# A change to a kernel

A Trainium2 kernel in raw Bass for eight cores. Each change is traced through the code before it is run; then its result is given, and at the end why.

## The inputs

From the reference program:

~~~python
D_MODEL = 1024
BATCH = 2
SEQ = 8192
DEPTH = 1
HEAD_DIM = 128
ATT_HEADS = 4
DILATED_PAIRS = ((128, 1), (512, 4), (2048, 16))
N_DIL_GROUPS = len(DILATED_PAIRS)
Q_W = N_DIL_GROUPS * ATT_HEADS * HEAD_DIM
KV_W = ATT_HEADS * HEAD_DIM
POOL_WINDOWS = (2, 4, 8, 16)
N_POOL_GROUPS = len(POOL_WINDOWS)
POOL_GROUP_DIM = 128
POOL_W = N_POOL_GROUPS * POOL_GROUP_DIM
MIX_W = KV_W + POOL_W
IN_W = Q_W + 2 * KV_W + POOL_W
BLOCK = 128
ROT_DIM = HEAD_DIM // 4
ROT_HALF = ROT_DIM // 2
ROPE_THETA = 500000.0
N_MEM = 256
X_HEADS = 4
X_W = X_HEADS * HEAD_DIM
D_FF = ((8 * D_MODEL // 3 + 255) // 256) * 256
EPS = 1e-6
NEG_INF = -1e30
kernel_name = "hybrid_pool_dilated_attn_block"
def setup_inputs(seed: int = 0) -> dict:
    key = jax.random.key(seed)
    ks = jax.random.split(key, 24)
    f32 = jnp.float32
    def w(k, shape, fan_in):
        return jax.random.normal(k, shape, f32) * (fan_in ** -0.5)
    def gain(k, shape):
        return 1.0 + 0.02 * jax.random.normal(k, shape, f32)
    x = jax.random.normal(ks[0], (BATCH, SEQ, D_MODEL), f32)
    mem = jax.random.normal(ks[1], (BATCH, N_MEM, D_MODEL), f32)
    offset = jax.random.randint(ks[2], (BATCH, 1), 0, 4096, dtype=jnp.int32)
    positions = jnp.arange(SEQ, dtype=jnp.int32)[None, :] + offset
    return {
        "x": x,
        "mem": mem,
        "positions": positions,
        "mix_norm_g": gain(ks[3], (DEPTH, D_MODEL)),
        "w_in": w(ks[4], (DEPTH, D_MODEL, IN_W), D_MODEL),
        "q_norm_g": gain(ks[5], (DEPTH, HEAD_DIM)),
        "k_norm_g": gain(ks[6], (DEPTH, HEAD_DIM)),
        "pool_w": w(ks[7], (DEPTH, N_POOL_GROUPS, POOL_GROUP_DIM, POOL_GROUP_DIM), POOL_GROUP_DIM),
        "pool_scale": gain(ks[8], (DEPTH, POOL_W)),
        "w_out": w(ks[9], (DEPTH, MIX_W, D_MODEL), MIX_W),
        "cross_norm_g": gain(ks[10], (DEPTH, D_MODEL)),
        "mem_norm_g": gain(ks[11], (DEPTH, D_MODEL)),
        "w_cq": w(ks[12], (DEPTH, D_MODEL, X_W), D_MODEL),
        "w_ckv": w(ks[13], (DEPTH, D_MODEL, 2 * X_W), D_MODEL),
        "cq_norm_g": gain(ks[14], (DEPTH, HEAD_DIM)),
        "ck_norm_g": gain(ks[15], (DEPTH, HEAD_DIM)),
        "w_co": w(ks[16], (DEPTH, X_W, D_MODEL), X_W),
        "ffn_norm_g": gain(ks[17], (DEPTH, D_MODEL)),
        "w_gate_up": w(ks[18], (DEPTH, D_MODEL, 2 * D_FF), D_MODEL),
        "w_down": w(ks[19], (DEPTH, D_FF, D_MODEL), D_FF),
    }
~~~

## The kernel

This version passes the check below. Parts that the changes do not touch are left out, as marked.

~~~python
import contextlib
import numpy as np
import concourse.bass as bass
import concourse.mybir as mybir
from concourse.bass_utils import run_bass_kernel_spmd
F32 = mybir.dt.float32
BF16 = mybir.dt.bfloat16
I32 = mybir.dt.int32
AF = mybir.ActivationFunctionType
ALU = mybir.AluOpType
N_CORES = 8
TOK = 2048
HALO = 2048
D = 1024
# ... lines 15 to 20 left out
C_QG, C_KG = 36, 37
NCOL = 38
SC = float(128.0 ** -0.5)
EPSV = 1e-6
# ... lines 25 to 27 left out
UNITS = [(_T, "k") for _T in range(4)] + [(_T, "v") for _T in range(4)]
for _T in range(4, 32):
    if _T < 16:
        UNITS += [(_T, "k"), (_T, "v")]
    else:
        UNITS += [(_T, "v"), (_T, "q0"), (_T, "q1"), (_T, "q2"), (_T, "k")]
        if _T == 16:
            UNITS += [(15, "u"), (16, "u")]
        elif _T < 28:
            UNITS += [(_T, "u")]
        elif _T == 31:
            UNITS += [(t, "u") for t in range(28, 32)]
NU = len(UNITS)
UNIT = numbered(UNITS)
QK = numbered([u for u in UNITS if u[1] not in "uv"])
UU = numbered([u for u in UNITS if u[1] == "u"])
PAIRS = []
W_SCALED = {8: 4, 9: 5, 10: 6, 11: 7, 12: 8, 13: 9, 14: 10, 15: 11}
for _T in range(32):
    PAIRS += [(_T, ("k",))] if _T < 16 else [(_T, ("q0", "q1")), (_T, ("q2", "k"))]
PAIR = numbered(PAIRS)
PAIR_OF = {(T, ws[-1]): (T, ws) for T, ws in PAIRS}
SLOTS = NU + 5
# ... lines 51 to 74 left out
    return 2 + sum(1 for v in NORM_SLOT.values() if v < k)
def gu_buffer(j):
    return {0: 0, 1: 2}.get(j, 1 - j % 2)
def gu_loads(j):
    return sum(1 for i in range(j + 1) if gu_buffer(i) == gu_buffer(j))
def x_place(T):
    return 4096 * ((T // 4 + 2) % 3) + 1024 * (T % 4) if T < 16 else 2048 * ((T // 2 - 8) % 3) + 1024 * (T % 2)
def pool_bank(T):
    return {30: 4, 31: 5}.get(T, 7)
def v_buffer(T):
    return T % 8 if T < 16 else T % 4
def v_stores(i, T=32):
    return 16 * sum(1 for t in range(T) if v_buffer(t) == i)
def turned_lag(T):
    return 6 if T < 31 else 5
def last_reader_of_x(T):
    return max(n for (t, _), n in UNIT.items() if t == T)
def scaled_counts(n):
    return (2 * (n + 1), 2 * (n + 1), 0) if n < 4 else (2 * (n + 1), 8 + n - 3, n - 3)
def build_program():
# ... lines 95 to 97 left out
    xn_d = dt("xn", [16, 128, 1024], F32)
# ... lines 99 to 118 left out
    with es:
        arena = es.enter_context(nc.sbuf_tensor("arena", [128, ARENA_BYTES // 4], F32))
        psall = es.enter_context(nc.psum_tensor("psall", [128, 8 * 512], F32))
        psb = [psall[:, i * 512:(i + 1) * 512] for i in range(8)]
# ... lines 123 to 133 left out
        def ap2(v, p0, npart, col0, dims):
            pstride = v.ap[0][0]
            return bass.AP(v.tensor, v.offset + p0 * pstride + col0, [[pstride, npart]] + [list(d) for d in dims])
        cols = view(0, NCOL, F32)
        ident = view(256, 128, BF16)
# ... lines 139 to 149 left out
        QT = [[view(SLAB[h] + 8 * KB + g * 4 * KB, 2048, BF16) for g in range(3)] for h in range(4)]
        wch = [view(108 * KB + c * 8 * KB, 4096, BF16) for c in range(6)]
        xb = view(156 * KB, 3 * 4096, BF16)
        xrow = [view(172 * KB + i * 4 * KB, 1024, F32) for i in range(2)]
        Z = 181 * KB + 256
        qs = [view(Z + i * 2 * KB, 1024, BF16) for i in range(3)]
        rt1 = [view(Z + 6 * KB + i * 2 * KB, 256, F32) for i in range(2)]
        rt2 = [view(Z + 7 * KB + i * 2 * KB, 256, F32) for i in range(2)]
        vst = [view(Z + 10 * KB + i * KB, 512, BF16) for i in range(4)]
        ust = [view(Z + 14 * KB + i * KB, 512, BF16) for i in range(3)]
        vst += [view(Z + (14 + i) * KB, 512, BF16) for i in range(4)]
        dst = [view(Z + 17 * KB + i * KB, 512, BF16) for i in range(2)]
        sqb1 = [view(Z + 19 * KB + i * KB, 512, BF16) for i in range(2)]
# ... lines 163 to 213 left out
        def col(i):
            return cols[:, i:i + 1]
        def xs(T, kc):
            return xb[:, x_place(T) + kc * 128:x_place(T) + kc * 128 + 128]
        S0, RR, EP, SQ, RQ = 0, 32, 64, 96, 160
        def st(base, i, n=1):
            return stat[:, base + i:base + i + n]
# ... lines 221 to 223 left out
        l_row = [sem(f"l_row{i}") for i in range(2)]
        l_wst = [sem(f"l_wst{i}") for i in range(4)]
        l_cols, l_tab, l_gain, l_ident = [sem("l_" + n) for n in ("cols", "tab", "gain", "ident")]
# ... lines 227 to 237 left out
        s_unit, s_gram, s_tr, s_conv, s_pmm = [sem("s_" + n) for n in ("unit", "gram", "tr", "conv", "pmm")]
        s_wA, s_wD, s_wP = [sem("s_w" + n) for n in "ADP"]
        s_init, s_ang, s_trig, s_poolw = [sem("s_" + n) for n in ("init", "ang", "trig", "poolw")]
        s_ms = sem("s_ms")
        s_s0, s_ep, s_rrl, s_rr = [sem("s_" + n) for n in ("s0", "ep", "rrl", "rr")]
        s_sq, s_red, s_rql, s_rq, s_qs, s_rope, s_ropet = [sem("s_" + n) for n in ("sq", "red", "rql", "rq", "qs", "rope", "ropet")]
        s_vst, s_ust, s_dst, s_pooled = [sem("s_" + n) for n in ("vst", "ust", "dst", "pooled")]
        s_trA, s_trD = sem("s_trA"), sem("s_trD")
        s_S, s_exp, s_pt, s_pv, s_rdl, s_rd, s_fin = [sem("s_" + n) for n in ("S", "exp", "pt", "pv", "rdl", "rd", "fin")]
# ... lines 247 to 253 left out
        def s_items(h, r4, g):
# ... lines 255 to 273 left out
            else:
                for k in [1, 3, 5, 7, 9, 11, 13, 15, 2, 4, 6, 8, 10, 12, 14, 0, 16]:
# ... lines 276 to 279 left out
                    elif k == 0:
                        pc = 512 + 448
                    elif k == 16:
# ... lines 283 to 286 left out
                    out.append((pc, 4 * n, kt[:, c0:c0 + 128],
                                ap2(QT[h][0], 0, 128, r4 * 128 + i0, [[512, 4], [1, n]]),
                                v1[vi][:, k * 128:(k + 1) * 128], (i0, [[128, 4], [1, n]])))
            return out
        def den_items(pt, g):
            if g == 2:
                return [(ap2(pt, 0, 128, hf * 128, [[256, 4], [1, 128]]), 0, [[1, 512]]) for hf in range(2)]
# ... lines 294 to 298 left out
        GU = [(half, fg, fl, t2) for half in range(2) for fg in range(11)
              for fl, t2 in ([(0, 0), (1, 0), (0, 1), (1, 1)] if fg == 0 else [(0, 0), (0, 1), (1, 0), (1, 1)])]
        DN = [(half, og, ol, t2) for half in range(2) for og in range(4) for ol in range(2) for t2 in range(2)]
        def pe_program(pe):
            def unit(s):
                T, what = UNITS[s]
                c = W_COL[what]
                bank = s % 6
                if s >= 6:
                    T5, what5 = UNITS[s - 6]
                    if what5 == "v":
                        pe.wait_ge(s_vst, T5 + 1)
                    elif what5 == "u":
                        pe.wait_ge(s_ust, UU[(T5, what5)])
                    else:
                        pe.wait_ge(s_qs, QK[(T5, what5)])
                pe.wait_ge(l_x[X_OF[T]], 16)
                n0 = 2 * W_ORDER.index(c)
                new = UNITS.index(next(u for u in UNITS if u[1] == what)) == s
                for kc in range(8):
# ... lines 319 to 323 left out
                    elif new and kc % 4 == 0:
# ... lines 325 to 328 left out
                    ins = pe.matmul(psb[bank], lhsT=xs(T, kc), rhs=wch[c][:, kc * 512:(kc + 1) * 512],
                                    start=kc == 0, stop=kc == 7)
                ins.then_inc(s_unit, 1)
            def gram(T):
                pe.wait_ge(l_x[X_OF[T]], 16)
                if T > 0:
                    pe.wait_ge(s_s0, T)
                for kc in range(8):
                    ins = pe.matmul(psb[7][:, 0:128], lhsT=xs(T, kc), rhs=xs(T, kc), start=kc == 0, stop=kc == 7)
                ins.then_inc(s_gram, 1)
            def turn(p):
                T, whats = PAIRS[p]
# ... lines 341 to 352 stand in the diff
                if first:
                    pe.wait_ge(l_bm, 16)
# ... lines 355 to 361 stand in the diff
                    pe.wait_ge(s_qs, len(QK))
                else:
                    pe.wait_ge(s_ust, UU[(28, "u")])
                bank = psb[pool_bank(T)]
                un, up = ust[T % 3], ust[(T - 1) % 3]
                for g in range(4):
                    b0 = (512 if first else 0) + g * 128
                    pe.matmul(bank[:, g * 128:(g + 1) * 128], lhsT=un[:, g * 128:(g + 1) * 128], rhs=Bm[:, b0:b0 + 128],
                              start=True, stop=False)
                    ins = pe.matmul(ap2(bank, 0, 128, g * 128, [[8, 16]]), lhsT=up[:, g * 128:(g + 1) * 128],
                                    rhs=Bedge[:, g * 16:(g + 1) * 16], start=False, stop=not first)
                    if first:
                        ins = pe.matmul(ap2(bank, 0, 128, g * 128, [[8, 16]]), lhsT=un[:, g * 128:(g + 1) * 128],
                                        rhs=Bedge[:, 64 + g * 16:64 + (g + 1) * 16], start=False, stop=True)
                ins.then_inc(s_conv, 1)
            def pmm(T):
# ... lines 378 to 380 left out
                for g in range(4):
                    ins = pe.matmul(psb[pool_bank(T)][:, g * 128:(g + 1) * 128], lhsT=poolw[:, g * 128:(g + 1) * 128],
                                    rhs=dst[T % 2][:, g * 128:(g + 1) * 128], start=True, stop=True)
                ins.then_inc(s_pmm, 1)
            def slot_rest(s):
                for back in (5, 3, 2):
                    if not 0 <= s - back < NU:
                        continue
                    u = UNITS[s - back]
                    if back == 5 and u in PAIR_OF:
                        turn(PAIR[PAIR_OF[u]] - 1)
                    if back == 3 and u[1] == "u" and u[0] >= 16:
                        pmm(u[0])
                    if back == 2 and u[1] == "u" and u[0] >= 16:
                        conv(u[0])
            seen = -1
            for s in range(NU):
# ... lines 398 to 404 stand in the diff
            def S_stage(u):
                h, r4, g = ATT[u]
                b0 = 2 * (u % 2)
                if u >= 2:
                    pe.wait_ge(s_exp, u - 1)
                if u == 0:
                    pe.wait_ge(s_vst, 32)
                    pe.wait_ge(s_qs, len(QK))
                    pe.wait_ge(s_trA, 16)
                    pe.wait_ge(s_trD, 32)
                if u <= 1:
                    pe.wait_ge(s_ust, UU[(30 + u, "u")])
                for (pc, n, kst, qmv, _, _) in s_items(h, r4, g):
                    b = b0 + pc // 512
                    ins = pe.matmul(psb[b][:, pc % 512: pc % 512 + n], lhsT=kst, rhs=qmv, start=True, stop=True)
                ins.then_inc(s_S, 1)
            def PV_stage(u):
                h, r4, g = ATT[u]
# ... lines 423 to 428 left out
                if g == 2 and c >= 2:
                    pe.wait_ge(s_fin, c - 1)
# ... lines 431 to 434 left out
                for n_, (pc, n, _, _, vt, (oc, od)) in enumerate(its):
                    pe.matmul(ap2(psb[nb_], 0, 128, oc, od), lhsT=vt, rhs=pt[:, pc:pc + n],
                              start=first and n_ == 0, stop=g == 0 and n_ == len(its) - 1)
                dens = den_items(pt, g)
                for n_, (mv, oc, od) in enumerate(dens):
                    ins = pe.matmul(ap2(psb[db_], 0, 128, oc, od), lhsT=ones, rhs=mv, start=first and n_ == 0,
                                    stop=g == 0 and n_ == len(dens) - 1)
                ins.then_inc(s_pv, 1)
# ... lines 443 to 449 left out
            def sum_bank(u):
                x = SUM[u] - 1
                if x < 2:
                    pe.wait_ge(s_exp, NA)
                else:
                    pe.wait_ge(s_sum, x - 1)
# ... lines 456 to 463 stand in the diff
                    src = attnT[:, kc * TOK + tb * 512: kc * TOK + tb * 512 + 512] if kc < 4 else \
                        pooled[:, (kc - 4) * TOK + tb * 512:(kc - 4) * TOK + tb * 512 + 512]
                    ins = pe.matmul(bank, lhsT=wout[:, kc * 1024 + oc * 128: kc * 1024 + oc * 128 + 128], rhs=src,
                                    start=kc == 0, stop=kc == 7)
                ins.then_inc(s_op, 1)
            def cross_out(tb, oc):
                bank = sum_bank(("c", tb, oc))
# ... lines 471 to 474 left out
                for kc in range(4):
                    ins = pe.matmul(bank, lhsT=wco[:, kc * 1024 + oc * 128: kc * 1024 + oc * 128 + 128],
                                    rhs=oc_[tb % 2][:, kc * 512:(kc + 1) * 512], start=kc == 0, stop=kc == 3)
                ins.then_inc(s_co, 1)
            def norm_sums(name, dens, n=512):
                i = NORM[name]
                bank = psb[6] if name == ("f", 3) else psb[7]
                if name == "mem":
                    pe.wait_ge(s_fin, 16)
# ... lines 484 to 489 left out
                for kc in range(8):
                    pe.wait_ge(s_nsq, 8 * i + kc + 1)
                    pe.matmul(bank[:, 0:n], lhsT=ones, rhs=rsq[kc][:, 0:n], start=kc == 0, stop=kc == 7).then_inc(s_nmm, 1)
            def mem_key(hh):
# ... lines 494 to 497 left out
                for kc in range(8):
                    if hh == 0 and kc % 4 == 0:
                        pe.wait_ge(l_wckv[kc // 4], 16)
                    ins = pe.matmul(psb[2 + hh % 2][:, 0:256], lhsT=wckv[:, kc * 1024 + hh * 128: kc * 1024 + hh * 128 + 128],
                                    rhs=memn[:, kc * 256:(kc + 1) * 256], start=kc == 0, stop=kc == 7)
                ins.then_inc(s_mk, 1)
# ... lines 504 to 508 left out
            def mem_value(mt):
                for kc in range(8):
                    ins = pe.matmul(psb[4 + mt], lhsT=memn[:, kc * 256 + mt * 128: kc * 256 + mt * 128 + 128],
                                    rhs=wckv[:, kc * 1024 + 512: kc * 1024 + 1024], start=kc == 0, stop=kc == 7)
                ins.then_inc(s_mv, 1)
            def query(k):
# ... lines 515 to 522 left out
                for kc in range(8):
                    ins = pe.matmul(psb[2 + k % 2], lhsT=wcq[:, kc * 512 + hh * 128: kc * 512 + hh * 128 + 128],
                                    rhs=hn[tb % 2][:, kc * 512:(kc + 1) * 512], start=kc == 0, stop=kc == 7)
                ins.then_inc(s_cq, 1)
# ... lines 527 to 596 left out
            for half in range(2):
                for n, (hf, fg, fl, t2) in enumerate(GU):
                    if hf != half:
                        continue
                    if fl == 0 and t2 == 0:
                        pe.wait_ge(l_wgu[gu_buffer(11 * half + fg)], 16 * gu_loads(11 * half + fg))
# ... lines 603 to 606 left out
                    if fg == 0 and fl == 0:
                        pe.wait_ge(s_nrm, 8 * (NORM[("f", 2 * half + t2)] + 1))
# ... lines 609 to 611 left out
                    for kc in range(8):
                        ins = pe.matmul(psb[2 + (2 * n) % 4], lhsT=w[:, kc * 512 + fl * 128: kc * 512 + fl * 128 + 128],
                                        rhs=hnh[:, kc * 1024 + t2 * 512: kc * 1024 + t2 * 512 + 512], start=kc == 0, stop=kc == 7)
                    ins.then_inc(s_g, 1)
# ... lines 616 to 621 left out
                    for kc in range(8):
                        ins = pe.matmul(psb[3 + (2 * n) % 4], lhsT=w[:, kc * 512 + 256 + fl * 128: kc * 512 + 256 + fl * 128 + 128],
                                        rhs=hnh[:, kc * 1024 + t2 * 512: kc * 1024 + t2 * 512 + 512], start=kc == 0, stop=kc == 7)
                    ins.then_inc(s_u, 1)
# ... lines 626 to 632 left out
                for on, (hf, og, ol, t2) in enumerate(DN):
# ... lines 634 to 638 left out
                    if on % 16 == 0:
                        pe.wait_ge(s_act, 44 * (half + 1))
# ... lines 641 to 644 left out
                    for f in range(22):
                        ins = pe.matmul(psb[on % 2], lhsT=wdn[m % 2][:, f * 256 + ol * 128: f * 256 + ol * 128 + 128],
                                        rhs=actv[f][:, t2 * 512:(t2 + 1) * 512], start=f == 0, stop=f == 21)
                    ins.then_inc(s_dn, 1)
        def turned_wait(pe, p):
            T, whats = PAIRS[p]
            if T < 16:
                pe.wait_ge(s_trD, p + 1)
            elif whats[0] == "q0":
                pe.wait_ge(s_trD, T + 1)
            else:
                pe.wait_ge(s_trA, T - 15)
        def act_program(act):
# ... lines 658 to 661 left out
            act.activation(out=ap2(SS, 0, 128, 16, ss3), in_=a3, func=AF.Sin)
            act.activation(out=ap2(SS, 0, 128, 0, ss3), in_=a3, func=AF.Sin, scale=-1.0)
            act.wait_ge(s_ang, 2)
            act.activation(out=cosT, in_=ang2, func=AF.Sin).then_inc(s_trig, 1)
            def scale_w(n, ks):
# ... lines 667 to 669 left out
                for k in ks:
                    kc = hf * 4 + k
                    act.activation(out=wch[c][:, kc * 512:(kc + 1) * 512], in_=wst[n % 4][:, k * 512:(k + 1) * 512],
                                   func=AF.Copy, scale=col(C_MIX + kc)).then_inc(s_wA, 1)
# ... lines 674 to 681 left out
                    act.wait_ge(s_wP, nP)
                act.dma_start(out=wst[n % 4], in_=w_in_d[c, hf]).then_inc(l_wst[n % 4], 16)
            def row_rms(T):
                i = T % 4
# ... lines 686 to 705 stand in the diff
                if n > 2:
                    act.wait_ge(s_red, n - 2)
                act.activation(out=sqb1[(n - 1) % 2], in_=psb[(UNIT[u] - 1) % 6], func=AF.Square).then_inc(s_sq, 1)
            def inverse(p):
                T, whats = PAIRS[p]
                a = st(RQ, (p % 4) * 8, 4 * len(whats))
                act.wait_ge(s_red, QK[(T, whats[-1])])
                act.wait_ge(s_ep, T + 1)
                act.activation(out=a, in_=st(SQ, (p % 4) * 8, 4 * len(whats)), func=AF.Ln, bias=st(EP, T % 4)).then_inc(s_rql, 1)
                act.wait_ge(s_rql, p + 1)
                act.activation(out=a, in_=a, func=AF.Exp, scale=-0.5).then_inc(s_rq, 1)
            def turned(p):
# ... lines 718 to 721 left out
                pb = psb[6].bitcast(BF16)
                act.activation(out=ap2(QT[0][2], 0, 128, 8 * (T - 16), [[10 * KB, 4], [128, 16], [1, 8]]),
                               in_=ap2(pb, 0, 128, 0, [[128, 4], [1, 16], [16, 8]]), func=AF.Copy, scale=col(C_QG))
                act.activation(out=ap2(KT[0], 0, 128, T * 128, [[10 * KB, 4], [1, 128]]),
                               in_=ap2(pb, 0, 128, 512, [[128, 4], [1, 128]]), func=AF.Copy, scale=col(C_KG)).then_inc(s_trA, 1)
            def evict(u):
                T, what = u
                act.wait_ge(s_unit, UNIT[u])
                act.wait_ge(s_rr, T + 1)
                if what == "v":
                    if T >= 8:
                        act.wait_ge(l_vst[v_buffer(T)], v_stores(v_buffer(T), T))
                    act.activation(out=vst[v_buffer(T)], in_=psb[(UNIT[u] - 1) % 6], func=AF.Copy,
                                   scale=st(RR, T % 4)).then_inc(s_vst, 1)
                else:
                    if T >= 18:
                        act.wait_ge(s_conv, min(T - 17, 16))
                    if T < 18:
                        act.wait_ge(l_vst[4 + T % 3], 32)
                    act.activation(out=ust[T % 3], in_=psb[(UNIT[u] - 1) % 6], func=AF.Copy,
                                   scale=st(RR, T % 4)).then_inc(s_ust, 1)
            def pool_in(T):
                act.wait_ge(s_conv, T - 15)
                if T >= 18:
                    act.wait_ge(s_pmm, T - 17)
                if T == 16:
                    act.wait_ge(l_vst[7], 32)
                act.activation(out=dst[T % 2], in_=psb[pool_bank(T)], func=AF.Copy).then_inc(s_dst, 1)
            def pool_out(T):
# ... lines 751 to 754 left out
                act.activation(out=ap2(pooled, 0, 128, (T - 16) * 8, [[2048, 4], [128, 16], [1, 8]]),
                               in_=ap2(psb[pool_bank(T)], 0, 128, 0, [[128, 4], [8, 16], [1, 8]]), func=AF.Copy).then_inc(s_pooled, 1)
            def unit_at(s):
                return UNITS[s] if 0 <= s < NU else None
            def slot_rest(s):
                u = unit_at(s - 1)
                if u is not None and u[1] in "uv":
                    evict(u)
                elif u is not None:
                    square(u)
                for back in (6, 5):
                    w = unit_at(s - back)
                    if w in PAIR_OF and back == turned_lag(w[0]):
                        turned(PAIR[PAIR_OF[w]] - 1)
                for late, lag in ((0, 4), (1, 3)):
                    w = unit_at(s - lag)
                    if w is not None and w[1] == "u" and w[0] >= 16 and (w[0] >= 28) == bool(late):
                        pool_out(w[0])
                for late, lag in ((0, 3), (1, 2)):
                    w = unit_at(s - lag)
                    if w is not None and w[1] == "u" and w[0] >= 16 and (w[0] >= 28) == bool(late):
                        pool_in(w[0])
                if u in PAIR_OF:
                    inverse(PAIR[PAIR_OF[u]] - 1)
            seen = -1
            for s in range(NU):
                T = max(t for t, _ in UNITS[:s + 1])
# ... lines 782 to 789 stand in the diff
                if UNITS[s] == (3, "k"):
                    scale_w(2, (1, 3))
                    scale_w(3, (1, 3))
                if UNITS[s][1] == "k" and T in (4, 5):
                    load_w(2 * T - 4)
                    load_w(2 * T - 3)
                if UNITS[s][1] == "k" and T in (9, 10, 11, 12):
                    load_w(T - 1)
                if s + 1 < NU and UNITS[s][1] == "v" and T < 16:
                    if T in W_SCALED:
                        scale_w(W_SCALED[T], (0, 2))
            def den_inverse(c):
                if c == 0:
                    act.wait_ge(s_unit, NU)
                if c >= 2:
                    act.wait_ge(s_fin, c - 1)
# ... lines 806 to 808 left out
                act.activation(out=rdt[c % 2], in_=rdt[c % 2], func=AF.Exp, scale=-1.0).then_inc(s_rd, 1)
            for u in range(NA):
                if u < 5:
                    slot_rest(NU + u)
                if u < 4:
                    act.wait_ge(s_unit, NU)
# ... lines 815 to 818 left out
                act.activation(out=Pt[u % 4], in_=psall[:, b0 * 512:(b0 + 2) * 512], func=AF.Exp,
                               scale=float(128.0 ** 0.5)).then_inc(s_exp, 1)
# ... lines 821 to 823 left out
            def norm_root(name, n=512):
                i = NORM[name]
                bank = psb[6] if name == ("f", 3) else psb[7]
# ... lines 827 to 830 left out
                if i == 1:
                    act.wait_ge(s_fin, 16)
                act.wait_ge(s_nmm, 8 * (i + 1))
                act.activation(out=rsd[i % 2][:, 0:n], in_=bank[:, 0:n], func=AF.Ln, bias=col(C_EPS), scale=1.0 / D).then_inc(s_rsl, 1)
                act.wait_ge(s_rsl, i + 1)
                act.activation(out=rsd[i % 2][:, 0:n], in_=rsd[i % 2][:, 0:n], func=AF.Exp, scale=-0.5).then_inc(s_rsd, 1)
            def mem_key(hh):
# ... lines 838 to 840 left out
                act.activation(out=msq[hh % 2], in_=psb[2 + hh % 2][:, 0:256], func=AF.Square).then_inc(s_mksq, 1)
            def mem_root(hh):
# ... lines 843 to 845 left out
                act.activation(out=msd[hh % 2], in_=psb[6][:, 0:256], func=AF.Ln, bias=col(C_EPS), scale=1.0 / 128).then_inc(s_mkl, 1)
                act.wait_ge(s_mkl, hh + 1)
                act.activation(out=msd[hh % 2], in_=msd[hh % 2], func=AF.Exp, scale=-0.5).then_inc(s_mkr, 1)
            def den_root(k):
# ... lines 850 to 854 left out
                act.activation(out=rdn[k % 2], in_=rdn[k % 2], func=AF.Exp, scale=-1.0).then_inc(s_crd, 1)
            def query_square(k):
# ... lines 857 to 861 left out
                act.activation(out=sqb[k % 2], in_=psb[2 + k % 2], func=AF.Square).then_inc(s_cqsq, 1)
            def query_root(k):
# ... lines 864 to 866 left out
                act.activation(out=sdr[k % 2], in_=psb[6], func=AF.Ln, bias=col(C_EPS), scale=1.0 / 128).then_inc(s_cql, 1)
                act.wait_ge(s_cql, k + 1)
                act.activation(out=sdr[k % 2], in_=sdr[k % 2], func=AF.Exp, scale=-0.5).then_inc(s_cqr, 1)
# ... lines 870 to 885 left out
            for mt in range(2):
                act.wait_ge(s_mv, mt + 1)
                act.activation(out=vc[:, mt * 512:(mt + 1) * 512], in_=psb[4 + mt], func=AF.Copy).then_inc(s_vc, 1)
# ... lines 889 to 912 left out
        def dve_program(dve):
            dve.memset(ones, 1.0).then_inc(s_init, 1)
            dve.wait_ge(l_cols, 16)
            dve.memset(cols[:, C_EPS:C_EPS + 1], EPSV).then_inc(s_init, 1)
            dve.memset(cols[0:32, C_QG:C_KG + 1], 1.0).then_inc(s_init, 1)
# ... lines 918 to 920 left out
            def chain(ins):
                steps[0] += 1
                ins.then_inc(s_angd, 1)
# ... lines 924 to 941 left out
            def scale_w(n, ks):
                c, hf = W_ORDER[n // 2], n % 2
                dve.wait_ge(l_wst[n % 4], 16 * (n // 4 + 1))
                for k in ks:
                    kc = hf * 4 + k
                    dve.tensor_scalar(out=wch[c][:, kc * 512:(kc + 1) * 512], in0=wst[n % 4][:, k * 512:(k + 1) * 512],
                                      scalar1=col(C_MIX + kc), scalar2=None, op0=ALU.mult).then_inc(s_wD, 1)
# ... lines 949 to 952 left out
            def row_sum(T):
                i = T % 4
                if T == 0:
                    dve.wait_ge(l_ident, 16)
                if T >= 4:
# ... lines 958 to 971 stand in the diff
                T, what = u
                pair = next(p for p in PAIRS if p[0] == T and what in p[1])
                p, j = PAIR[pair] - 1, pair[1].index(what)
                dve.wait_ge(s_sq, n)
                if p >= 4:
                    dve.wait_ge(s_rql, p - 3)
                dve.tensor_reduce(out=st(SQ, (p % 4) * 8 + j * 4, 4), in_=sqb1[(n - 1) % 2].rearrange("p (h d) -> p h d", h=4),
                                  axis=mybir.AxisListType.X, op=ALU.add).then_inc(s_red, 1)
            def normed(p):
                T, whats = PAIRS[p]
                dve.wait_ge(s_rq, p + 1)
                if p >= 3:
                    dve.wait_ge(s_tr, p - 2)
                for j, what in enumerate(whats):
                    bank = (UNIT[(T, what)] - 1) % 6
                    dve.tensor_tensor(out=ap2(qs[p % 3], 0, 128, j * 512, [[128, 4], [1, 128]]),
                                      in0=ap2(psb[bank], 0, 128, 0, [[128, 4], [1, 128]]),
                                      in1=ap2(stat, 0, 128, RQ + (p % 4) * 8 + j * 4, [[1, 4], [0, 128]]), op=ALU.mult).then_inc(s_qs, 1)
            def turned(p):
                T, whats = PAIRS[p]
                if whats[0] == "q2":
                    return
                pb = psb[6].bitcast(BF16)
                if p == 0:
                    dve.wait_ge(s_init, 3)
                if p == 16:
                    dve.wait_ge(s_wA, 24)
                    dve.wait_ge(s_wD, 16)
                    dve.wait_ge(s_wP, 8)
# ... lines 1001 to 1007 stand in the diff
                        ins = dve.tensor_scalar(out=ap2(QT[0][g], 0, 128, 8 * (T - 16), [[10 * KB, 4], [128, 16], [1, 8]]),
                                                in0=ap2(pb, 0, 128, g * 512, [[128, 4], [1, 16], [16, 8]]), scalar1=col(C_QG),
                                                scalar2=None, op0=ALU.mult)
                    ins.then_inc(s_trD, 1)
            def slot_rest(s):
                if 2 <= s < NU + 2 and UNITS[s - 2] in PAIR_OF:
                    normed(PAIR[PAIR_OF[UNITS[s - 2]]] - 1)
                if 1 <= s < NU + 1 and UNITS[s - 1][1] not in "uv":
                    reduce(UNITS[s - 1])
                for back in (6, 5):
                    if 0 <= s - back < NU and UNITS[s - back] in PAIR_OF and back == turned_lag(UNITS[s - back][0]):
                        turned(PAIR[PAIR_OF[UNITS[s - back]]] - 1)
            seen = -1
            for s in range(NU):
                T = max(t for t, _ in UNITS[:s + 1])
# ... lines 1023 to 1026 left out
                if UNITS[s] == (3, "k"):
                    scale_w(2, (0, 2))
                    scale_w(3, (0, 2))
                if UNITS[s][1] == "v" and T < 16:
# ... lines 1031 to 1054 left out
            def finish(c):
                h, r4 = c // 4, c % 4
                if c == 0:
                    dve.wait_ge(s_unit, NU)
                dve.wait_ge(s_rd, c + 1)
                dve.tensor_tensor(out=attnT[:, h * 2048 + r4 * 512:h * 2048 + (r4 + 1) * 512], in0=psb[4 + c % 2], in1=rdt[c % 2],
                                  op=ALU.mult).then_inc(s_fin, 1)
# ... lines 1062 to 1157 left out
            def down(on):
                half, og, ol, t2 = DN[on]
# ... lines 1160 to 1185 left out
        def pool_program(pool):
            def wload(out, in_, s):
                pool.dma_start(out=out, in_=in_, max_dma_last_dim=4096).then_inc(s, 16)
            def load_x(i):
                T0, n = X_LOADS[i]
                o = xb[:, x_place(T0):x_place(T0) + n * 1024].rearrange("p (t c) -> p t c", t=n)
                if 12 <= T0 < 22:
                    pool.wait_ge(s_unit, max(last_reader_of_x(t) for t in range(T0 - 12, T0 - 12 + n)))
                elif T0 >= 22:
                    pool.wait_ge(s_unit, max(last_reader_of_x(t) for t in (T0 - 6, T0 - 5)))
# ... lines 1196 to 1202 left out
            def scale_w(n, ks):
# ... lines 1204 to 1206 left out
                for k in ks:
                    kc = hf * 4 + k
                    pool.tensor_scalar(out=wch[c][:, kc * 512:(kc + 1) * 512], in0=wst[n % 4][:, k * 512:(k + 1) * 512],
                                       scalar1=col(C_MIX + kc), scalar2=None, op0=ALU.mult).then_inc(s_wP, 1)
            def rope(p):
# ... lines 1212 to 1226 left out
                pool.tensor_tensor(out=ap2(tg, 0, 128, 0, wide), in0=ap2(q_, 0, 128, 0, heads), in1=gain, op=ALU.mult).then_inc(s_ropet, 1)
# ... lines 1228 to 1230 left out
                pool.tensor_tensor(out=ap2(t1, 0, 128, 0, t3), in0=ap2(tg, 0, 128, 0, t3), in1=cc, op=ALU.mult).then_inc(s_ropet, 1)
                pool.tensor_tensor(out=ap2(t2, 0, 128, 0, t3), in0=swp, in1=sn, op=ALU.mult).then_inc(s_ropet, 1)
                pool.wait_ge(s_ropet, 3 * p + 3)
                pool.tensor_tensor(out=src, in0=ap2(t1, 0, 128, 0, t3), in1=ap2(t2, 0, 128, 0, t3), op=ALU.add).then_inc(s_rope, 1)
# ... lines 1235 to 1259 left out
            pool.wait_ge(s_unit, NU)
# ... lines 1261 to 1329 left out
            for half in range(2):
                for j in range(11 * half if half else 4, 11 * half + 11):
                    load_gu(j)
                for m in range(4 * half if half else 2, 4 * half + 4):
                    load_dn(m)
        def sp_program(sp):
            def load_w(n):
                c, hf = W_ORDER[n // 2], n % 2
                sp.dma_start(out=wst[n % 4], in_=w_in_d[c, hf]).then_inc(l_wst[n % 4], 16)
            def store_v(T):
                sp.wait_ge(s_vst, T + 1)
# ... lines 1341 to 1351 stand in the diff
            load_w(1)
            sp.wait_ge(l_x[1], 16)
            load_w(2)
            load_w(3)
# ... lines 1356 to 1363 stand in the diff
                if T == 8:
                    sp.wait_ge(s_ang, 2)
                    sp.dma_start(out=psc, in_=psc_d).then_inc(l_psc, 16)
                    sp.dma_start(out=pwf, in_=pw_d).then_inc(l_pwf, 16)
            def load_v(h):
                i = h % 2
                vd = v_dram[h]
                if h == 0:
# ... lines 1372 to 1378 stand in the diff
                    sp.wait_ge(s_unit, NU)
                if h >= 2:
                    sp.wait_ge(s_pv, 12 * (h - 1))
                sp.dma_start(out=v16[i].rearrange("p (a c) -> p a c", a=2),
                             in_=vd.rearrange("(a p r) d -> p a (r d)", a=2, r=16)).then_inc(l_v16[i], 16)
                sp.dma_start(out=v4[i].rearrange("p (a c) -> p a c", a=5),
                             in_=vd[1536:4096].rearrange("(a p r) d -> p a (r d)", a=5, r=4)).then_inc(l_v4[i], 16)
                sp.dma_start(out=v1[i].rearrange("p (a c) -> p a c", a=17),
                             in_=vd[1920:4096].rearrange("(a p) d -> p a d", a=17)).then_inc(l_v1[i], 16)
            def load_h(tb):
                sp.wait_ge(s_S, 12 * min(tb + 2, 4))
                sp.dma_start(out=hT[:, tb * 4096:(tb + 1) * 4096], in_=xr_d[tb]).then_inc(l_h[tb], 16)
# ... lines 1391 to 1396 left out
            sp.wait_ge(s_pv, 36)
            sp.dma_start(out=memf, in_=mem_d).then_inc(l_memf, 16)
            load_h(2)
            load_h(3)
            for on, (half, og, ol, t2) in enumerate(DN):
                oc, tb = og * 2 + ol, half * 2 + t2
                sp.wait_ge(s_ost, on + 1)
                sp.dma_start(out=outT_v[:, oc, tb * 512:(tb + 1) * 512], in_=ost[on % 3]).then_inc(l_ost[on % 3], 16)
            for i in range(3):
                sp.wait_ge(l_ost[i], 16 * len(range(i, 32, 3)))
# ... lines 1407 to 1432 left out
def _tables(first):
# ... lines 1434 to 1438 left out
    for g, w in enumerate((2, 4, 8, 16)):
# ... lines 1440 to 1448 left out
        back = np.arange(96, 128)[:, None] - 128
# ... lines 1450 to 1481 left out
def kernel(x, mem, positions, mix_norm_g, w_in, q_norm_g, k_norm_g, pool_w, pool_scale, w_out,
# ... lines 1483 to 1487 left out
    B, S, _ = x.shape
# ... lines 1489 to 1554 left out
~~~

## The check

Each version is built for the chip and then run in the instruction-level simulator with its race detector on. The run must end, and the outputs must be finite and agree with the reference within bounds. A version can fail by a data race, a semaphore race, a deadlock, NaN or inf, wrong values, a read of memory that it has not written, or a refusal by the build. The simulator fills memory that was never written with NaN and refuses most reads of bytes that still belong to an earlier tile.

## Change 1, to the kernel above

~~~diff
--- before.py
+++ after.py
@@ -341,12 +341,15 @@
                 if p == 0:
                     pe.wait_ge(l_ident, 16)
                 pe.wait_ge(s_rope, p + 1)
-                if p >= 1:
+                if 2 <= p <= 16:
+                    turned_wait(pe, p - 2)
+                if p >= 16:
                     turned_wait(pe, p - 1)
                 pb = psb[6].bitcast(BF16)
+                half = 512 * (p % 2) if p < 16 else 0
                 nh = 4 * len(whats)
                 for h in range(nh):
-                    ins = pe.transpose(out=pb[:, h * 128:(h + 1) * 128], in_=qs[p % 3][:, h * 128:(h + 1) * 128], identity=ident)
+                    ins = pe.transpose(out=pb[:, half + h * 128:half + (h + 1) * 128], in_=qs[p % 3][:, h * 128:(h + 1) * 128], identity=ident)
                 ins.then_inc(s_tr, 1)
             def conv(T):
                 first = T == 16
@@ -355,7 +358,7 @@
                     pe.wait_ge(l_edge, 16)
                 pe.wait_ge(s_ust, UU[(T, "u")])
                 if first:
-                    pe.wait_ge(s_s0, 16)
+                    pe.wait_ge(s_s0, 17)
                 elif T < 30:
                     pe.wait_ge(s_pooled, T - 16)
                 elif T == 30:
@@ -398,7 +401,7 @@
                 T = max(t for t, _ in UNITS[:s + 1])
                 if T > seen:
                     seen = T
-                    if T < 16:
+                    if T < 17:
                         gram(T)
                 unit(s)
                 slot_rest(s)
@@ -456,8 +459,8 @@
                 return psb[x % 2]
             def out_unit(tb, oc):
                 bank = sum_bank(("o", tb, oc))
-                if tb == 0 and oc == 0:
-                    pe.wait_ge(s_fin, 16)
+                if oc == 0:
+                    pe.wait_ge(s_fin, 13 + tb)
                 for kc in range(8):
                     if tb == 0 and oc == 0 and kc % 4 == 0:
                         pe.wait_ge(l_wout[kc // 4], 16)
@@ -686,20 +689,20 @@
                 if T >= 4:
                     act.wait_ge(s_vst, T - 3)
                 act.wait_ge(s_init, 3)
-                if T < 16:
+                if T < 17:
                     act.wait_ge(s_s0, T + 1)
                 else:
-                    act.wait_ge(s_ms, T - 15)
+                    act.wait_ge(s_ms, T - 16)
                 act.activation(out=st(RR, i), in_=st(S0, i), func=AF.Ln, bias=col(C_EPS),
-                               scale=1.0 if T < 16 else 1.0 / D).then_inc(s_rrl, 1)
+                               scale=1.0 if T < 17 else 1.0 / D).then_inc(s_rrl, 1)
                 act.wait_ge(s_rrl, T + 1)
                 act.activation(out=st(RR, i), in_=st(RR, i), func=AF.Exp, scale=-0.5).then_inc(s_rr, 1)
             def row_square(T):
                 i = T % 4
-                act.wait_ge(l_row[T % 2], 16 * ((T - 16) // 2 + 1))
+                act.wait_ge(l_row[(T + 1) % 2], 16 * ((T - 17) // 2 + 1))
                 act.wait_ge(s_ep, T - 3)
                 act.wait_ge(s_rrl, T - 3)
-                act.activation(out=xrow[T % 2], in_=xrow[T % 2], func=AF.Square, accum_out=st(S0, i)).then_inc(s_ms, 1)
+                act.activation(out=xrow[(T + 1) % 2], in_=xrow[(T + 1) % 2], func=AF.Square, accum_out=st(S0, i)).then_inc(s_ms, 1)
             def square(u):
                 n = QK[u]
                 act.wait_ge(s_unit, UNIT[u])
@@ -782,8 +785,6 @@
                 slot_rest(s)
                 if T > seen:
                     seen = T
-                    if T == 16:
-                        row_square(16)
                     row_rms(T)
                 if UNITS[s][1] == "q0" and 17 <= T < 31 or UNITS[s] == (16, "u"):
                     row_square(T + 1)
@@ -958,14 +959,14 @@
                     dve.wait_ge(s_rr, T - 3)
                     whats = ("k",) if T - 4 < 16 else ("q2", "k")
                     dve.wait_ge(s_rq, PAIR[(T - 4, whats)])
-                if T < 16:
+                if T < 17:
                     dve.wait_ge(s_gram, T + 1)
                     dve.scalar_tensor_tensor(out=junkD, in0=psb[7][:, 0:128], scalar=1.0 / D, in1=ident, op0=ALU.mult, op1=ALU.mult,
                                              accum_out=st(S0, i)).then_inc(s_s0, 1)
                     dve.wait_ge(s_s0, T + 1)
                 else:
-                    dve.wait_ge(s_ms, T - 15)
-                dve.tensor_scalar(out=st(EP, i), in0=st(S0, i), scalar1=128 * EPSV if T < 16 else 128 * EPSV / D, scalar2=128 * EPSV * EPSV,
+                    dve.wait_ge(s_ms, T - 16)
+                dve.tensor_scalar(out=st(EP, i), in0=st(S0, i), scalar1=128 * EPSV if T < 17 else 128 * EPSV / D, scalar2=128 * EPSV * EPSV,
                                   op0=ALU.mult, op1=ALU.add).then_inc(s_ep, 1)
             def reduce(u):
                 n = QK[u]
@@ -1001,7 +1002,7 @@
                 dve.wait_ge(s_tr, p + 1)
                 if T < 16:
                     dve.tensor_scalar(out=ap2(KT[0], 0, 128, T * 128, [[10 * KB, 4], [1, 128]]),
-                                      in0=ap2(pb, 0, 128, 0, [[128, 4], [1, 128]]), scalar1=col(C_KG), scalar2=None,
+                                      in0=ap2(pb, 0, 128, 512 * (p % 2), [[128, 4], [1, 128]]), scalar1=col(C_KG), scalar2=None,
                                       op0=ALU.mult).then_inc(s_trD, 1)
                 else:
                     for g in range(2):
@@ -1341,11 +1342,11 @@
                 sp.dma_start(out=v_dram[:, T * 128:(T + 1) * 128, :].rearrange("h t d -> t h d"),
                              in_=vst[v_buffer(T)].rearrange("p (h d) -> p h d", h=4)).then_inc(l_vst[v_buffer(T)], 16)
             def load_row(T):
-                if T < 18:
-                    sp.wait_ge(s_unit, last_reader_of_x(13 if T == 16 else 15))
+                if T < 19:
+                    sp.wait_ge(s_unit, last_reader_of_x(13 if T == 17 else 15))
                 else:
-                    sp.wait_ge(s_ms, T - 17)
-                sp.dma_start(out=xrow[T % 2], in_=xn_d[T - 16]).then_inc(l_row[T % 2], 16)
+                    sp.wait_ge(s_ms, T - 18)
+                sp.dma_start(out=xrow[(T + 1) % 2], in_=xn_d[T - 16]).then_inc(l_row[(T + 1) % 2], 16)
             sp.dma_start(out=tab, in_=tab_d).then_inc(l_tab, 16)
             sp.dma_start(out=cols, in_=cols_d).then_inc(l_cols, 16)
             load_w(0)
@@ -1356,8 +1357,6 @@
             for T in range(32):
                 store_v(T)
                 if T == 14:
-                    load_row(16)
-                if T == 16:
                     load_row(17)
                 if 16 <= T < 30:
                     load_row(T + 2)
@@ -1372,7 +1371,7 @@
                     for b in range(8):
                         sp.wait_ge(l_vst[b], v_stores(b))
                 if h == 0:
-                    sp.wait_ge(s_ms, 16)
+                    sp.wait_ge(s_ms, 15)
                 if h <= 1:
                     sp.wait_ge(s_unit, max(last_reader_of_x(t) for t in range(20, 28)))
                 if h == 1:
~~~

### Trace

1. Hunks in order.
- `turn`: for 2<=p<=15 the wait drops from `turned_wait(p-1)` to `turned_wait(p-2)`. Outputs alternate between halves of PSUM bank 6 (bf16 columns 0-511 and 512-1023).
- `conv`: `s_s0` 16 becomes 17.
- PE loop: `gram` also runs for T=16 (bank 7, `s_gram`).
- `out_unit`: `s_fin` 16 once becomes 13+tb at each oc==0.
- `row_rms`, `row_square`: T=16 moves to the gram route; `s_ms` counts and `xrow` parity shift.
- ACT loop: `row_square(16)` removed.
- `row_sum`: boundary 17, with matching `s_ms` counts.
- DVE `turned`: input offset `512 * (p % 2)`.
- SP: `load_row` is renumbered, its call for 16 is removed, and `load_v` waits for `s_ms` 15.

2. `turn`, data addresses. For p<16 `whats` is `("k",)`, so nh=4 and the write covers 512 bf16 columns from `half`. The DVE reads four blocks of 128 from `512 * (p % 2)`, and p equals T there, so writer and reader agree. Trip p=0: half 0, no turned wait. Trip p=1: half 512, no wait, and that half is unused. Trip p=2: `turned_wait(0)` waits for `s_trD` 1, so half 0 has been read. Trip p=15: waits for `s_trD` 14, which covers turned(13), the earlier user of half 512. Trip p=16 writes all 1024 columns and waits on both 14 and 15. For p>=17 the wait is the old one. No bytes are overwritten before being read.

3. `turn`, banks. Each element has 2 bytes, so both halves lie in `psb[6]`, one 2 KiB bank, and each access covers all 128 partitions. Question: can PE write half 1 of bank 6 while DVE reads half 0? Trip p=9: `pe.wait_ge(s_rope, 10)` and `turned_wait(pe, 7)`, that is `s_trD` >= 8. The DVE's turned(8) produces `s_trD` 9, so neither of these waits names it. Does another wait order turned(8) before turn(9)?

4. Take a = slot of (9,"k"). With k and v alternating, (8,"k") is at a-2. DVE runs normed(9) at a+2 (lag 2) and turned(8) at (a-2)+6 = a+4. So the `s_qs` that feeds rope(9) precedes turned(8) on DVE, and `s_rope` 10 does not imply `s_trD` 9.
PE runs turn(9) at a+5. The unit there waits for slot a-1, (8,"v"), through `s_vst`. That is an ACT eviction, scaled by `s_rr` of T=8.
The nearest gram, T=11 at a+4, waits for `s_s0` 11, which is row_sum(10) from DVE slot a+2, before a+4. unit(a+4) waits for slot a-2, (8,"k"), normed at DVE slot a.
None of the printed waits reaches turned(8). In the other direction, turned(8) waits only for `s_tr` 9, which turn(8) gives, not turn(9).
So turn(9)'s transposes and turned(8)'s read are unordered both ways. The old `turned_wait(p-1)` was the edge that separated them.

5. Does disjoint addressing save it? The Trainium skill's PSUM page says that two different engines on one bank and 32-partition quadrant at once raise a collision, and that disjoint columns do not help; it says to guard by bank, not by address. Here both engines touch all four quadrants of bank 6. The suspicion stands for p=1 to 15: a bank conflict between PE write and DVE read. The has_written clearing by a transpose harms nothing, as nothing in the bank accumulates at that time.

6. `conv(16)` and `gram(16)`. gram(16) waits for `l_x` of tile 16, which the unit right after it needs too, and for `s_s0` 16, so the bank 7 read of gram(15) is over. DVE's row_sum(16) waits for `s_gram` 17 and gives `s_s0` 17. conv(16) reuses bank 7 after `s_s0` 17, so the larger wait is required and present. gram(16) is issued slots before conv(16) at lag 2 after (16,"u"), so it forms no cycle.

7. Scale of T=16. row_sum multiplies the gram diagonal by 1/D into `st(S0, 0)`; row_rms uses scale 1.0 and EP uses `128 * EPSV`, all under T<17. ACT waits for `s_s0` 17. The values are consistent.

8. `s_ms` counts. row_square runs for 17 at (16,"u"), then for 18 to 31 at q0 of 17 to 30: 15 increments. T=17 waits for T-16=1 and T=31 for 15, so `load_v` with 15 is the full count. Each square is issued before its row_rms on ACT. row_square(17) writes S0 slot 1 after `s_ep` 14 and `s_rrl` 14, both readers of T=13. Closed.

9. `xrow`. T=17 goes to index 0 and T=18 to index 1, each with `l_row` 16; T=19 goes to index 0 with 32; T=31 has (14//2+1)*16 = 128 on index 0, its eighth load. `xrow[0]` at 172 KiB overlays xb elements 8192-10239, tiles 12 and 13, covered by `last_reader_of_x(13)`. `xrow[1]` overlays 14 and 15, covered by `last_reader_of_x(15)`. Tiles 16 and up stay below 6144. load_row(19) waits for `s_ms` 1, the square of 17 in the same buffer; load_row(31) waits for 13, the square of 29. SP calls 17 at T=14, then 18 to 31: no row is missing. load_row(18) after store_v(16) waits for (15,"u"), a T=16 unit whose eviction does not need row 18. No cycle shows.

10. `out_unit`. It reads `attnT` at h*2048 + tb*512 for h=0..3. finish(c) writes h*2048 + r4*512, so the last writer for tb is c=12+tb, reached at `s_fin` 13+tb. Banks 0 and 1 are held by `s_exp` NA in `sum_bank`. The mem norm keeps its own `s_fin` 16. The surrounding calls are among the omitted lines; the printed ones show no fault.

11. Weighing. The row renumbering, the added gram and the `s_fin` split close. The half-bank double buffer leaves PE writes and DVE reads of bank 6 unordered from the first pairs, on any schedule by dependence. Addresses do not overlap, so only a bank-level view makes it a failure; a purely byte-level detector would let it pass with right values. The forecast is a PSUM bank conflict, at the first transposes, between `turn(p)` and the DVE's `turned(p-1)`.

Verdict before the run: it fails with a data race (chance of passing: 34 in 100).

### Result

The version failed with a data race.

~~~text
PsumBankConflict: PSUM bank conflict (core 0): DVE READ(psall) and the earlier PE WRITE(psall) both use PSUM bank 6, partitions 0-31, and nothing orders them: the earlier instruction is PE instruction #96 and engine DVE is only synchronized with PE instructions through #84.
Prior Instruction I-175 :  PE Matmult out=[dt.bfloat16@psall_set+7040:[[8192, 128], [1, 128]]] in=[dt.bfloat16@arena_set+128:[[105984, 128], [1, 128]], dt.bfloat16@arena_set+94208:[[105984, 128], [1, 128]]] start_tensor_calc=True stop_tensor_calc=True is_transpose=True tile_size=(128, 128) tile_position=(0, 0)  update:S[s_tr]++1
Current Instruction I-8941 : DVE TensorScalarPtr out=[dt.bfloat16@arena_set+14336:[[105984, 128], [10240, 4], [1, 128]]] in=[dt.bfloat16@psall_set+6144:[[8192, 128], [1, 512]], dt.float32@arena_set+37:[[52992, 128], [1, 1]]] op0=AluOpType.mult reverse0=False op1=AluOpType.bypass reverse1=False apply_transpose=False is_tensor_scalar_addr=False is_scalar_tensor_tensor=False is_tensor_tensor_scan=False negate_second_output=False  update:S[s_trD]++1
~~~

## Trying a fix

Steps 3 to 5 found it. PE #96 is the last transpose of `turn(1)`: psall 7040 = 6144 + 512 + 3*128. DVE I-8941 reads 6144, `turned(0)`, synchronized only through PE #84. The lagged `turned_wait(pe, p - 2)` is at fault; the repair tried here supplies `p - 1`.

~~~diff
--- before.py
+++ after.py
@@ -342,7 +342,5 @@
                     pe.wait_ge(l_ident, 16)
                 pe.wait_ge(s_rope, p + 1)
-                if 2 <= p <= 16:
-                    turned_wait(pe, p - 2)
-                if p >= 16:
+                if p >= 1:
                     turned_wait(pe, p - 1)
                 pb = psb[6].bitcast(BF16)
~~~

Every `turn(p)` now follows `turned(p - 1)`, so PE never writes bank 6 during that read, while the halves, the added gram, the row renumbering and the split `s_fin` waits stay. The wait brings no new count: `s_trD` p is reached without `turn(p)`. The risk is a second fault hidden by the early stop: left-out lines after `out_unit` may have rested on `s_fin` 16, or `junkD` may overlay something at T=16. The printed counts close, so passing is likely. Chance of passing: 84 in 100.

The patched version passed the check.

The pass confirms that with `turned_wait(pe, p - 1)` back, the conflict is gone and the check finds no fault behind it; no chip ran the patched version. The patch cures the fault. It gives up the overlap of `turn(p)` with `turned(p - 1)` for p < 16, so `half` and the DVE's `512 * (p % 2)` now serve no purpose and could be dropped. The row renumbering, the added gram and the split `s_fin` waits passed together, none tested alone.

## Why change 1 failed

The deciding rule comes from the message and the Trainium skill's PSUM page: bank and quadrant count, not columns. `half` separates columns only. Before the change, `turned_wait(pe, p - 1)` held each transpose until the previous read was done. That page measured the error and wrong reads for a TensorE write beside a VectorE read, so on a chip this version can raise the error and read wrong data when the two overlap in time.

The trace in hindsight. The forecast was right. Step 5 decided it, applying the bank rule to the missing edge found in steps 3 and 4.

Step 5 overreaches with "for p=1 to 15". At p=4, `turned(3)` runs in DVE slot 9 (3 + 6) and `normed(4)` in slot 10 (8 + 2). `turn(4)` waits for `s_rope` 5, so that pair is likely ordered by the same `s_qs` link that step 4 uses; rope's own wait is left out.

Step 6 is wrong to call the larger wait in `conv(16)` required. `conv(16)` also waits for the `s_ust` count of (16, "u"). That eviction waits for `s_rr` 17, which `row_rms(16)` gives only after `s_s0` 17, so the read of bank 7 is already ordered. Step 11's "from the first pairs" is borne out by the message.

The result settles step 11's doubt about a byte-level detector: the check works by bank. Steps 4 and 10 lean partly on left-out lines; the patched version's pass, with the `s_fin` split still in it, agrees with step 10.

To carry over. When a wait between a TensorE write and a VectorE read is relaxed to double-buffer PSUM, check that the two buffers lie in different banks (or quadrants) or that another wait still orders the two accesses, because disjoint columns of one bank still collide.
